# A change to a kernel

A Trainium2 kernel in raw Bass. Each change is traced through the code before it is run; then its result is given, and at the end why.

## The inputs

From the reference program:

~~~python
D_MODEL = 1024
BATCH = 1
SEQ = 2048
DEPTH = 1
HEAD_DIM = 64
ATTN_WIDTH = D_MODEL // 2
N_HEADS = ATTN_WIDTH // HEAD_DIM
N_KV_HEADS = 2
KV_GROUP = N_HEADS // N_KV_HEADS
KV_WIDTH = N_KV_HEADS * HEAD_DIM
WINDOW = 128
ATTN_BLOCK = 128
ROPE_THETA = 10000.0
NEG_INF = -1e30
LRU_WIDTH = D_MODEL - ATTN_WIDTH
LRU_BLOCKS = 8
LRU_BLOCK_DIM = LRU_WIDTH // LRU_BLOCKS
CONV_WIDTH = 4
LRU_C = 8.0
MIX_WIDTH = ATTN_WIDTH + LRU_WIDTH
IN_WIDTH = ATTN_WIDTH + 2 * KV_WIDTH + 2 * LRU_WIDTH
N_EXPERTS = 64
TOP_K = 8
N_GROUPS = 8
TOPK_GROUPS = 4
D_EXPERT = D_MODEL // 4
ROUTED_SCALE = 2.5
MOE_BLOCK = 128
ALPHA = (2.0 * DEPTH) ** 0.25
BETA = (8.0 * DEPTH) ** -0.25
NORM_EPS = 1e-5
kernel_name = "hymba_swa_rglru_moe_deepnorm"
_drawn_inputs = setup_inputs
def setup_inputs(seed: int = 0) -> dict:
    key = jax.random.key(seed)
    ks = jax.random.split(key, 32)
    L = DEPTH
    f32 = jnp.float32
    def nrm(k, shape, scale):
        return jax.random.normal(k, shape, f32) * scale
    u = jax.random.uniform(ks[8], (L, LRU_WIDTH), f32, minval=0.9, maxval=0.999)
    s = u ** (1.0 / LRU_C)
    lam = jnp.log(s) - jnp.log1p(-s)
    return {
        "x": nrm(ks[0], (BATCH, SEQ, D_MODEL), 1.0),
        "w_in": nrm(ks[1], (L, D_MODEL, IN_WIDTH), D_MODEL ** -0.5),
        "conv_w": nrm(ks[2], (L, CONV_WIDTH, LRU_WIDTH), CONV_WIDTH ** -0.5),
        "conv_b": nrm(ks[3], (L, LRU_WIDTH), 0.02),
        "w_rg": nrm(ks[4], (L, LRU_BLOCKS, LRU_BLOCK_DIM, LRU_BLOCK_DIM), LRU_BLOCK_DIM ** -0.5),
        "b_rg": nrm(ks[5], (L, LRU_WIDTH), 0.02),
        "w_ig": nrm(ks[6], (L, LRU_BLOCKS, LRU_BLOCK_DIM, LRU_BLOCK_DIM), LRU_BLOCK_DIM ** -0.5),
        "b_ig": nrm(ks[7], (L, LRU_WIDTH), 0.02),
        "lam": lam,
        "sinks": nrm(ks[9], (L, N_HEADS), 0.5),
        "g_attn": 1.0 + nrm(ks[10], (L, ATTN_WIDTH), 0.02),
        "g_lru": 1.0 + nrm(ks[11], (L, LRU_WIDTH), 0.02),
        "w_out": nrm(ks[12], (L, MIX_WIDTH, D_MODEL), MIX_WIDTH ** -0.5 * BETA),
        "ln1_g": 1.0 + nrm(ks[13], (L, D_MODEL), 0.02),
        "ln1_b": nrm(ks[14], (L, D_MODEL), 0.02),
        "w_router": nrm(ks[15], (L, D_MODEL, N_EXPERTS), D_MODEL ** -0.5),
        "e_bias": nrm(ks[16], (L, N_EXPERTS), 0.01),
        "w_gate": nrm(ks[17], (L, N_EXPERTS, D_MODEL, D_EXPERT), D_MODEL ** -0.5),
        "w_up": nrm(ks[18], (L, N_EXPERTS, D_MODEL, D_EXPERT), D_MODEL ** -0.5),
        "w_down": nrm(ks[19], (L, N_EXPERTS, D_EXPERT, D_MODEL), D_EXPERT ** -0.5 * BETA),
        "ws_gate": nrm(ks[20], (L, D_MODEL, D_EXPERT), D_MODEL ** -0.5),
        "ws_up": nrm(ks[21], (L, D_MODEL, D_EXPERT), D_MODEL ** -0.5),
        "ws_down": nrm(ks[22], (L, D_EXPERT, D_MODEL), D_EXPERT ** -0.5 * BETA),
        "ln2_g": 1.0 + nrm(ks[23], (L, D_MODEL), 0.02),
        "ln2_b": nrm(ks[24], (L, D_MODEL), 0.02),
    }
def setup_inputs(seed=0):
    import zlib
    import numpy as np
    out = dict(_drawn_inputs(seed))
    spreads = {}
    factors = {'b_rg': 4.924, 'b_ig': 4.215, 'sinks': 4.88, 'ln2_g': 2.912, 'ln2_b': 2.849}
    for name, (base, spread) in spreads.items():
        noise = np.random.default_rng([zlib.crc32(name.encode()), seed]).standard_normal(out[name].shape)
        drawn = base * np.exp(spread * noise) if base else spread * noise
        out[name] = __import__('jax').numpy.asarray(drawn.astype(out[name].dtype))
    for name, factor in factors.items():
        out[name] = (out[name] * factor).astype(out[name].dtype)
    return out
~~~

## The kernel

This version passes the check below. Parts that the changes do not touch are left out, as marked.

~~~python
from contextlib import ExitStack
import numpy as np
import concourse.bass as bass
from concourse import mybir
P = 128
D = 1024
SEQ = 2048
TILES = SEQ // P
KC = D // P
HD = 64
HEADS = 8
KVH = 2
ATT = 512
LRU = 512
LC = LRU // P
TAPS = 4
IN_W = 1792
Q_COL, KV_COL, XR_COL, YG_COL = 0, 512, 768, 1280
GROUP = 4
GT = GROUP * P
GROUPS = TILES // GROUP
EXPERTS = 64
TOP_K = 8
EGROUPS = 8
EG_SIZE = EXPERTS // EGROUPS
TOPK_GROUPS = 4
FE = 256
ROUTED_SCALE = 2.5
BLOCKS = SEQ * TOP_K // P + EXPERTS
QUADS = 4
QP = P // QUADS
PIECE = (D + EXPERTS) // QUADS
WIDE = PIECE + EXPERTS // QUADS
ROWS = SEQ + P
ALPHA = 2.0 ** 0.25
EPS = 1e-5
NEG = -1e30
LRU_C = 8.0
W_SLOTS = 2
# ... lines 40 to 45 stand in the diff
WORDS = BLOCKS + AHEAD
NEXT_BIT, RANK_BIT, FIRST_BIT = 6, 12, 19
F = mybir.dt.float32
FR = mybir.dt.float32r
I32 = mybir.dt.int32
U32 = mybir.dt.uint32
ALU = mybir.AluOpType
ACT = mybir.ActivationFunctionType
AX = mybir.AxisListType
def carry_wait(eng, passed):
    eng.sem_inc(passed, 1)
class Bank:
    def __init__(self, ctx, nc, name, shape, sem):
        self.tile = ctx.enter_context(nc.psum_tensor(name, shape, F))
        self.full = sem(name + "_full")
# ... lines 61 to 73 left out
def bcast(ap, axis, n):
    pairs = [list(x) for x in ap.ap]
    pairs.insert(axis, [0, n])
    return bass.AP(tensor=ap.tensor, offset=ap.offset, ap=pairs)
def wo_view(raw_gu):
    return raw_gu[:].rearrange("p s k n -> p (s k n)").rearrange("p (k n) -> p k n", n=D)
def mixed_view(raw_d, n):
    return raw_d[:, 0, n, :].rearrange("p (k n) -> p k n", k=KC)
def mixer(nc, x, w_in, conv_w, conv_b, w_rg, b_rg, w_ig, b_ig, lam, sinks, g_attn, g_lru,
          ident, ident_h, cos_h, sin_h, mask_h, maskf_h, split_d, mixed, ssa, ssl,
          w_out, raw_gu, raw_d, wo_hi, wo_lo, shared, early):
    wo_in, wohi_s, wolo_s, mixed_in = early
    spent = []
    with ExitStack() as ctx:
        def sb(name, shape, dt=F):
            return ctx.enter_context(nc.sbuf_tensor(name, shape, dt))
        def sem(name):
            spent.append(nc.alloc_semaphore(name=name))
# ... lines 92 to 104 left out
        rows = sb("rows", [(TAPS + 5) * LC, P])
# ... lines 106 to 109 left out
        sp = sb("sp", [P, 8, LC])
# ... lines 111 to 120 left out
        V = sb("V", [P, GROUP + 1, P])
# ... lines 122 to 125 left out
        mx, nm, ds, es, den, dtot, rden = (small[:, i, :] for i in range(7))
# ... lines 127 to 141 left out
        T = {name: Use(psT[k % 2]) for k, name in enumerate(names)}
# ... lines 143 to 169 left out
        def raw_pieces(b):
            c = b % LC
            if b < LC:
                return [(slice(4 * h, 4 * h + 4), raw_xr[h](slice(0, 4), c)) for h in range(2)]
            if c < 2:
                return [(slice(0, KC), raw_yg01[:, :, c * P:(c + 1) * P])]
            return [(slice(4 * h, 4 * h + 4), raw_yg23[h][:, :, (c - 2) * P:(c - 1) * P]) for h in range(2)]
# ... lines 177 to 227 left out
        def _(sp_):
# ... lines 229 to 245 left out
            def load_wo(q):
                dst = wo_view(raw_gu)[:, 2 * q:2 * q + 2, :]
                if q >= 2:
                    sp_.dma_start(dst, w_out[0, 2 * q * P:(2 * q + 2) * P, :].rearrange("(k p) n -> p k n", p=P)).then_inc(wo_in[q], 16)
                    return
                for j in range(KVH):
                    rows = w_out[0, j * ATT // KVH:(j + 1) * ATT // KVH, :].rearrange("(c d) n -> d c n", d=HD)
                    sp_.dma_start(dst[j * HD:(j + 1) * HD], rows[:, 2 * q:2 * q + 2, :]).then_inc(wo_in[q], 16)
# ... lines 254 to 261 left out
            for h, t_ in enumerate((RG, IG)):
# ... lines 263 to 317 left out
            for n in range(2):
                sp_.dma_start(mixed_view(raw_d, n), mixed[n]).then_inc(mixed_in[n], 16)
# ... lines 320 to 363 left out
        def _(act):
            with nc.allow_non_contiguous_dma("small constants"):
                act.dma_start(lamc, lam[0].rearrange("(c p) -> p c", p=P)).then_inc(ident_lam_in, 16)
                act.dma_start(rows[0:TAPS * LC, :], conv_w[0].rearrange("k (c p) -> (k c) p", p=P)).then_inc(rows_in, 16)
                for i, v in ((0, conv_b), (1, b_rg), (2, b_ig), (4, g_lru)):
                    at = (TAPS + i) * LC
                    act.dma_start(rows[at:at + LC, :], v[0].rearrange("(c p) -> c p", p=P)).then_inc(rows_in, 16)
                at = (TAPS + 3) * LC
                for j in range(KVH):
                    act.dma_start(rows[at:at + LC, j * HD:(j + 1) * HD],
# ... lines 374 to 411 left out
            def sigmoid(name, dst, bias, c, g):
# ... lines 413 to 418 left out
                nc.scalar.activation(dst[:, c, :], u.tile[:], ACT.Sigmoid, bias=bias[:, c:c + 1]).then_inc(u.bank.done, 1)
# ... lines 420 to 454 left out
            def exps(i):
                act.wait_ge(ds_s, i + 1)
                nc.scalar.activation(es, ds, ACT.Exp)
# ... lines 458 to 553 left out
            for c in range(KC):
                act.wait_ge(wo_in[c // 2], 32 if c < 4 else 16)
                nc.scalar.activation(wo_hi[:, c, :], wo_view(raw_gu)[:, c, :], ACT.Copy).then_inc(wohi_s, 1)
            square_o(TILES - 1)
        @block.vector
        def _(dve):
            def low_x(t, g):
                u = T["x", t, g]
                dve.wait_ge(xhi_s, GROUP * g + t + 1)
                at = slice(t * P, (t + 1) * P)
                nc.vector.tensor_tensor(xT[1][:, :, at], u.tile[:], xT[0][:, :, at], ALU.subtract).then_inc(u.bank.done, 1)
# ... lines 565 to 569 left out
            def low_qkv():
                for n in range(4):
                    raw, cols = (raw_q, slice(0, KV_COL)) if n < 2 else (raw_kv, slice(KV_COL, XR_COL))
                    ks = slice(4 * (n % 2), 4 * (n % 2) + 4)
# ... lines 574 to 626 left out
            def gate(c, g):
# ... lines 628 to 633 left out
            def rope_part(part, i):
# ... lines 635 to 645 left out
                last = nc.vector.tensor_tensor(r1[:, :, 1, :], v[:, :, 0, :], s1, ALU.mult)
                if part:
                    if i % GROUP == GROUP - 1:
                        nc.vector.tensor_copy(V[:, 0, :], u.tile[:, P:2 * P])
                    last = nc.vector.tensor_copy(V[:, i % GROUP + 1, :], u.tile[:, P:2 * P])
                last.then_inc(u.bank.done, 1)
# ... lines 652 to 668 left out
            def scores_max(i):
# ... lines 670 to 677 left out
                nc.vector.tensor_tensor(ds, nm, nsink[:], ALU.subtract).then_inc(ds_s, 1)
# ... lines 679 to 709 left out
            for g in range(GROUPS):
# ... lines 711 to 779 left out
                if g < GROUPS - 1:
                    for c in range(LC):
                        gate(c, g)
            scan(GROUPS - 1, range(2, LC))
            divide(TILES - 1)
            for c in range(LC):
                gate(c, GROUPS - 1)
# ... lines 787 to 791 left out
            for c in range(WO_EARLY):
                dve.wait_ge(wohi_s, c + 1)
                nc.vector.tensor_tensor(wo_lo[:, c, :], wo_view(raw_gu)[:, c, :], wo_hi[:, c, :],
# ... lines 795 to 797 left out
        def _(pe):
# ... lines 799 to 825 left out
            def qkv(i):
                t = i % GROUP
                for name, col, n, pieces in (("q", Q_COL, ATT, 2), ("kv", KV_COL, 2 * P, 4)):
# ... lines 829 to 832 left out
                    for p, (w, x_, k) in enumerate(passes):
# ... lines 834 to 924 left out
            def turn_rows():
# ... lines 926 to 929 left out
                nc.tensor.transpose(u.tile[:, 0, 0:n], rows[:], ident[0:n, 0:n]).then_inc(u.bank.full, 1)
# ... lines 931 to 967 left out
class Step:
    def __init__(self, turn, k):
        self.n, self.turn, self.slot = turn * 2 + k, turn + k // 2, k % 2
    def next(self):
        return Step(self.turn, 1) if self.slot == 0 else Step(self.turn, 2)
    def wait(self, eng, sem, behind=0, per=1, of=None):
        eng.wait_ge(sem, (self.n + 1 - behind) * per + ((of - per) if of else 0))
# ... lines 975 to 977 left out
    def wait_slot(self, eng, sems, behind=0, per=1):
        eng.wait_ge(sems[self.slot], (self.turn + 1 - behind) * per)
def nothing(s):
    pass
def two_deep(eng, steps, head, tail):
# ... lines 983 to 995 left out
    last = steps // 2 - 1
    both(Step(last, 1), Step(last, 0))
    for f in tails:
        f(Step(last, 1))
def loads_ahead(eng, steps, load, store, last_store=None):
    load(Step(0, 0))
    with eng.Fori(0, steps // 2 - 2) as i:
        for k in range(2):
            load(Step(i, k + 1))
            store(Step(i, k))
    turn = steps // 2 - 2
    load(Step(turn, 1))
    for n in range(4):
        (store if n < 2 or last_store is None else last_store)(Step(turn, n))
def output_and_route(nc, passed, x, w_out, ln1_g, ln1_b, w_router, e_bias, ident, before_h, mixed, ssa, ssl,
                     htab, hT_d, mask, cum, raw_gu, raw_d, wo_hi, wo_lo, early, prefetch, row_out, hT_out, wt_out, acc, kept_out, spent, ahead, load_consts):
    wohi_s, wolo_s, mixed_in = early[1:]
    s_hi, s_lo, psG, psA, shared_in, hi_s, lo_s, first_in, gu_s = ahead
# ... lines 1014 to 1016 left out
    with ExitStack() as ctx:
        def sb(name, shape, dt=F):
            return ctx.enter_context(nc.sbuf_tensor(name, shape, dt))
        def ps(name, shape):
            return ctx.enter_context(nc.psum_tensor(name, shape, F))
        def sem(name):
            used_up.append(nc.alloc_semaphore(name=name))
            return used_up[-1]
        wo = wo_view(raw_gu)
        wr = sb("wrouter", [P, KC, EXPERTS])
        before = sb("before", [P, EGROUPS, EGROUPS])
# ... lines 1028 to 1033 left out
        mT = [mixed_view(raw_d, i) for i in range(2)]
# ... lines 1035 to 1166 left out
        def _(act):
# ... lines 1168 to 1191 left out
            def split_high(c):
                if c == 0:
                    act.wait_ge(shared_in, 16 * 3)
                nc.scalar.activation(s_hi[:, 2 * c:2 * c + 2, :], raw_gu[:, 1, 2 * c:2 * c + 2, :], ACT.Copy).then_inc(hi_s, 1)
# ... lines 1196 to 1218 left out
        def _(dve):
# ... lines 1220 to 1261 left out
            def group_scores(r):
# ... lines 1263 to 1267 left out
                for i in range(w):
                    at = slice(i * EGROUPS, (i + 1) * EGROUPS)
                    last = nc.vector.tensor_tensor(sel[:, at, :, :], bcast(s[:, at, :], 2, 2), bcast(b, 2, 2), ALU.add)
                link(last)
                first = sel[:, 0:G, 0, :]
                partner = bass.AP(tensor=first.tensor, offset=first.offset + 1,
# ... lines 1274 to 1285 left out
            def allowed(r):
# ... lines 1287 to 1292 left out
                for i in range(w):
                    last = nc.vector.max(top[:, i, :], msel[:, i, :])
                link(last)
                for i in range(w):
                    last = nc.vector.match_replace(out=rep[:, i, :], in_to_replace=top[:, i, :], in_values=msel[:, i, :],
                                                   imm_value=4 * NEG)
                link(last)
# ... lines 1300 to 1312 left out
            def split_low(c):
                dve.wait_ge(hi_s, c + 1)
                nc.vector.tensor_tensor(s_lo[:, 2 * c:2 * c + 2, :], raw_gu[:, 1, 2 * c:2 * c + 2, :], s_hi[:, 2 * c:2 * c + 2, :],
# ... lines 1316 to 1356 left out
        def _(pe):
            passes = ((mT_hi, wo_hi), (mT_hi, wo_lo), (mT_lo, wo_hi))
            def half(n, acc, k0, hf):
                for part, (left, right) in enumerate(passes):
# ... lines 1361 to 1375 left out
            def first_tile():
                pe.wait_ge(mhi_s, 1)
                for part, (left, right) in enumerate(passes):
# ... lines 1379 to 1433 left out
def gather_pieces(nc, htab, to, at, done):
    for g in range(QUADS):
        nc.gpsimd.indirect_dma_start(out=to[:, g, 0:PIECE], out_offset=None, in_=htab.rearrange("r a w -> (r a) w"),
                                     in_offset=bass.IndirectOffsetOnAxis(ap=at[:, g:g + 1], axis=0)).then_inc(done, 16)
def place_and_share(nc, ident, consts, place_in, mask, cum, dpf, dbf, table, n_turns, idx, pidx, tails_s, xg, gi, gi_s, x_in,
                    shared_in, raw_gu, raw_d, htab, hT_d, acc, prefetch_first, prefetch_second, row_out, hT_out, wt_out, kept_out, acc_out, spent, ahead, first_weights):
    s_hi, s_lo, psG, psO, _, _, _, _, gu_s = ahead
    trif, iota, token, blockno = consts
    hT, hT_hi, hT_lo, away, split, guhi_s, gulo_s, loaded = first_weights
# ... lines 1443 to 1445 left out
    with ExitStack() as ctx:
        def sb(name, shape, dt=F):
            return ctx.enter_context(nc.sbuf_tensor(name, shape, dt))
        def ps(name, shape):
            return ctx.enter_context(nc.psum_tensor(name, shape, F))
        def sem(name):
            return ctx.enter_context(nc.semaphore(name))
# ... lines 1453 to 1480 left out
        be = sb("be", [P, 4, 2])
# ... lines 1482 to 1526 left out
        d_pieces = [(raw_d[:, 1, c, :], s_d[:, 0, c, :], s_d[:, 1, c, :]) for c in range(FE // P)]
        PIECES = len(d_pieces)
        block = ctx.enter_context(nc.Block())
        halves = (slice(0, KC // 2), slice(KC // 2, KC))
# ... lines 1531 to 1593 left out
        def _(act):
# ... lines 1595 to 1610 left out
            def places(n):
                if compared(n):
                    act.wait_ge(away_s, n // 3 + 1)
                else:
# ... lines 1615 to 1619 left out
                    for k in range(TOP_K):
                        last = nc.scalar.activation(away[n % 2][:, k, :], iota[:, 0:P], ACT.Abs, scale=-1.0, bias=dpf[:, n, k:k + 1])
                    last.then_inc(abs_s, 1)
# ... lines 1623 to 1628 left out
                    nc.scalar.activation(OP[n % RING][:], away[n % 2][:], ACT.Relu, scale=token[:, TILES + n:TILES + n + 1],
                                         bias=token[:, n:n + 1]).then_inc(hotp_s, 1)
            high(2)
            for k in range(2):
                act.wait_ge(wt_out[k], 16 * TILES // 2)
            silu(0)
            for raw, hi, lo in d_pieces:
                nc.scalar.activation(hi, raw, ACT.Copy).then_inc(shared_hi_s, 1)
            for n in range(EARLY):
                if n + 1 < EARLY:
                    silu(n + 1)
                high_HT(n)
                if n + 3 < EARLY:
                    high(n + 3)
# ... lines 1643 to 1650 stand in the diff
                for t in dispatched(n):
                    places(t)
                if n == EARLY - 3:
                    for t in dispatched(n + 1):
                        places(t)
        @block.vector
        def _(dve):
            done = [0]
            def link(ins):
                done[0] += 1
                ins.then_inc(seq, 1)
                dve.wait_ge(seq, done[0])
            def low(n):
                dve.wait_ge(hThi_s, n - DONE + 1)
# ... lines 1665 to 1693 left out
            def positions():
# ... lines 1695 to 1698 left out
                for n in range(TILES):
                    last = nc.vector.max(d8[:, n, :], dm[:, n, :])
                link(last)
# ... lines 1702 to 1716 left out
            def indices():
# ... lines 1718 to 1724 left out
                for a in range(QUADS):
                    for g in range(QUADS):
                        last = nc.vector.tensor_scalar(pidx[a * QP:(a + 1) * QP, :, g], idx[g * QP:(g + 1) * QP, :], float(QUADS), float(a),
                                                       ALU.mult, ALU.add)
                last.then_inc(idx_s, 1)
# ... lines 1730 to 1745 left out
            def codes():
# ... lines 1747 to 1749 left out
                at = be[:, 0, :]
                for q, bit in ((1, RANK_BIT), (2, NEXT_BIT)):
                    link(nc.vector.scalar_tensor_tensor(out=be[:, 0, :], in0=be[:, q, :], scalar=float(1 << bit), in1=at,
                                                        op0=ALU.mult, op1=ALU.add))
                nc.vector.scalar_tensor_tensor(out=code[:], in0=be[:, 3, :], scalar=float(1 << FIRST_BIT), in1=at,
# ... lines 1755 to 1762 left out
            def split_low(pieces, first):
                for n, (raw, hi, lo) in enumerate(pieces):
# ... lines 1765 to 1786 left out
            for n in range(EARLY):
# ... lines 1788 to 1796 left out
                if n == EARLY - 2:
                    indices()
                    dve.wait_ge(guhi_s, 1)
                    nc.vector.tensor_tensor(split[:, 1, halves[0], :], raw_gu[:, 0, halves[0], :], split[:, 0, halves[0], :],
# ... lines 1801 to 1814 left out
        def _(pe):
            pe.wait_ge(cast_s, 3)
            nc.tensor.matmul(psC[:, 0:EXPERTS], ones[:], cumb[:, TILES, :], start=True, stop=True).then_inc(count_s, 1)
            def row_ranks():
                pe.wait_ge(tri_s, 1)
                for hf in range(2):
                    t8 = slice(hf * 8, hf * 8 + 8)
# ... lines 1822 to 1855 left out
            def down(n):
# ... lines 1857 to 1862 left out
                for hf in range(2):
                    for part, (left, right) in enumerate(((HT_hi, 0), (HT_hi, 1), (HT_lo, 0))):
# ... lines 1865 to 1874 left out
            row_ranks()
            turn_H(0)
            gate_up(2, (0, 1, 2))
            down(0)
            for n in range(1, EARLY):
                turn_H(n)
                if n + 2 < EARLY:
                    gate_up(n + 2, (0,))
                    down(n)
                    gate_up(n + 2, (1, 2))
                for t in dispatched(n):
                    dispatch(t)
                if n == EARLY - 2:
                    nc.tensor.matmul(psD[:, 0:BLOCKS], zr[:, 0:P], zr[:], start=False, stop=True, skip_group_check=True).then_inc(disp_s, 1)
# ... lines 1889 to 1898 stand in the diff
        def sb(name, shape, dt=F):
            return ctx.enter_context(nc.sbuf_tensor(name, shape, dt))
        def ps(name, shape):
            return ctx.enter_context(nc.psum_tensor(name, shape, F))
        def sem(name):
            return ctx.enter_context(nc.semaphore(name))
        HALF = KC // 2
        gu_hi, gu_lo = gu[:, :, 0], gu[:, :, 1]
        sb("gap5", [P, 112])
        d_hi = sb("d_hi", [P, 2, FE // P, D], FR)
        d_lo = sb("d_lo", [P, 2, FE // P, D], FR)
        xT_hi = [sb(f"xT_hi{i}", [P, KC, P], FR) for i in range(2)]
        xT_lo = [sb(f"xT_lo{i}", [P, KC, P], FR) for i in range(2)]
        xF = [sb(f"xF{i}", [P, KC + 1, P]) for i in range(2)]
# ... lines 1913 to 1921 left out
        gate_in, up_in, down_in = loaded
# ... lines 1923 to 1940 left out
        def load(eng, ap, high):
            _, v = nc.values_load_multi_w_load_instructions(
                ap, engines=[eng.engine], min_val=0, max_val=high,
                skip_runtime_bounds_check_because="the tables hold block counts and expert numbers clamped on the chip")
# ... lines 1945 to 1947 left out
        class Entry:
# ... lines 1949 to 1957 left out
            def slot(self):
# ... lines 1959 to 1961 left out
        def entries(eng, first, n):
            ap = table[0:1, first:first + n] if isinstance(first, int) else table[0:1, bass.ds(first, n)]
            return [Entry(v) for v in load(eng, ap, (1 << FIRST_BIT + 1) - 1)]
        GU_SPLITS = 2
        def parts(raw, slot):
            def piece(t, at, k):
                return t[:, bass.ds(at, 1) if not isinstance(at, int) else slice(at, at + 1), k, :].rearrange("p a k n -> p (a k) n")
            for t, hi, lo, k in ((wgu, gu_hi, gu_lo, slice(0, HALF)), (wgu, gu_hi, gu_lo, slice(HALF, KC)),
                                 (wd, d_hi, d_lo, slice(0, FE // P))):
                yield piece(t, raw, k), piece(hi, slot, k), piece(lo, slot, k)
        def when_first(eng, entry, body):
            with eng.If(entry.first() > 0):
                body()
            with eng.Else():
                eng.sem_inc(passed, 1)
        def steps(i):
            for n in range(TURN):
                s = Step(i * (TURN // 2) + n // 2, n % 2)
                yield n, s, n % 2
        def turns(eng, body):
            nt = eng.value_load(n_turns[0:1, 0:1], min_val=0, max_val=BLOCKS // TURN)
            with eng.Fori(0, BLOCKS // TURN // BUNCH) as j:
                with eng.If(j * BUNCH < nt):
                    with eng.Fori(0, BUNCH) as q:
                        i = j * BUNCH + q
                        with eng.If(i < nt):
                            body(i)
                        with eng.Else():
                            eng.sem_inc(passed, 1)
                with eng.Else():
                    eng.sem_inc(passed, 1)
            return nt
        @block.sync
        def _(sp):
            with sp.Fori(0, EXPERTS // W_SLOTS - 1) as i:
# ... lines 1997 to 2002 stand in the diff
                            sp.wait_ge(dlo_s, before)
# ... lines 2004 to 2013 stand in the diff
                carry_wait(sp, passed)
# ... lines 2015 to 2022 stand in the diff
                pool.wait_ge(turned_s, b - 1)
                nc.gpsimd.tensor_copy(gi[b % 2][:], pidx[:, b, :]).then_inc(gi_s, 1)
                pool.wait_ge(gi_s, b + 1)
                gather_pieces(nc, htab, xg[b % 2], gi[b % 2], x_in[b % 2])
            for k in range(2):
                pool.wait_ge(acc_out[k], 16 * EARLY // 2)
            def body(i):
                for n, s, k in steps(i):
                    pool.wait_ge(next_gi_s, s.n + 1)
                    carry_wait(pool, passed)
                    gather_pieces(nc, htab, xg[k], gi[k], x_in[k])
                    s.wait(pool, si_s)
                    s.wait(pool, y_s)
                    pool.wait_ge(added[1 - k], (s.turn + k) * 16)
                    carry_wait(pool, passed)
                    nc.gpsimd.indirect_dma_start(out=acc, out_offset=bass.IndirectOffsetOnAxis(ap=si[k][:, 0:1], axis=0),
# ... lines 2039 to 2042 left out
            carry_wait(pool, passed)
        @block.scalar
        def _(act):
            def high_x(nth, slot):
                act.wait_ge(turned_s, nth)
                nc.scalar.activation(xT_hi[slot][:], xF[slot][:, 0:KC, :], ACT.Copy).then_inc(xhi_s, 1)
            def gather_index(b, slot):
                act.wait_ge(turned_s, b - 1)
                carry_wait(act, passed)
                nc.scalar.activation(gi[slot][:], pidx[:, bass.ds(b, 1), :].rearrange("p a g -> p (a g)"), ACT.Copy).then_inc(next_gi_s, 1)
            def scatter_index(s, k):
                act.wait_ge(added[k], s.turn * 16)
                carry_wait(act, passed)
                nc.scalar.activation(si[k][:], idx[:, bass.ds(s.n, 1)], ACT.Copy).then_inc(si_s, 1)
            def high(src, dst, done):
# ... lines 2058 to 2077 stand in the diff
                    high(src, hi, dhi_s)
            def silu(nth, slot, products):
                act.wait_ge(gu_s, nth)
                if products is not None:
                    act.wait_ge(H_s, products)
                nc.scalar.activation(sg[:], psG[slot][:, 0:FE], ACT.Silu).then_inc(silu_s, 1)
            high(*pieces[2][0:2], dhi_s)
            when_first(act, block0, lambda: split_gate_up(block0, None))
            silu(1, 0, None)
            high_x(2, 1)
            when_first(act, block0, lambda: split_down(block0, None))
            when_first(act, block1, lambda: split_gate_up(block1, 1))
            def body(i):
                nexts = entries(act, i * TURN + 1, TURN + 1)
                for n, s, k in steps(i):
# ... lines 2093 to 2104 left out
        def _(dve):
            def turn_x(slot, gathered, ahead):
                dve.wait_ge(x_in[slot], gathered * 16 * QUADS)
                if ahead is not None:
                    dve.wait_ge(wturn_s, ahead)
                    dve.wait_ge(xhi_s, ahead)
                carry_wait(dve, passed)
                nc.vector.transpose(xF[slot][:, 0:KC, :].rearrange("p c (g j) -> p c g j", g=QUADS),
                                    xg[slot][:, :, 0:D // QUADS].rearrange("p g (i c) -> p c g i", c=KC))
                nc.vector.transpose(xF[slot][:, KC, :].rearrange("p (g j) -> p g j", g=QUADS),
                                    xg[slot][:, :, D // QUADS:WIDE]).then_inc(turned_s, 1)
            def low_x(nth, slot):
                dve.wait_ge(xhi_s, nth)
                nc.vector.tensor_tensor(xT_lo[slot][:], xF[slot][:, 0:KC, :], xT_hi[slot][:], ALU.subtract).then_inc(xlo_s, 1)
            def low(n, src, hi, dst):
                nc.vector.tensor_tensor(dst, src, hi, ALU.subtract).then_inc(dlo_s if n == 2 else gulo_s, 1)
            block0, block1 = entries(dve, 0, 2)
            pieces = list(parts(0, 1))
            def split_first(n):
                dve.wait_ge(*((dhi_s, 1) if n == 2 else (guhi_s, n + 1)))
                carry_wait(dve, passed)
                low(n, *pieces[n])
            def split(entry, n):
                raw = within(entry.next() & 1, 0, 1)
                src, hi, lo = list(parts(raw, 1 - entry.slot()))[n]
# ... lines 2130 to 2133 left out
                carry_wait(dve, passed)
                low(n, src, hi, lo)
            def pair_weight(entry, nth, slot):
                dve.wait_ge(wturn_s, nth)
                carry_wait(dve, passed)
                nc.vector.tensor_copy(pairw[slot][:], psW[:, bass.ds(entry.column(), 1)]).then_inc(pairw_s, 1)
            def product(nth, slot):
# ... lines 2141 to 2144 left out
                nc.vector.scalar_tensor_tensor(out=H[slot][:], in0=psG[slot][:, FE:2 * FE], scalar=pairw[slot][:],
# ... lines 2146 to 2179 left out
        def _(pe):
            def turn_weights(nth, slot):
# ... lines 2182 to 2184 left out
                carry_wait(pe, passed)
                nc.tensor.transpose(psW[:], xF[slot][:, KC, :], ident[:]).then_inc(wturn_s, 1)
            def gate_up_high(nth, slot, entry):
# ... lines 2188 to 2191 left out
                w = entry.slot()
                carry_wait(pe, passed)
                for n, right in enumerate((gu_hi, gu_lo)):
                    for c in range(KC):
                        nc.tensor.matmul(psG[slot][:], xT_hi[slot][:, c, :],
                                         right[:, bass.ds(w, 1), c, :].rearrange("p a n -> p (a n)"),
                                         start=(n == 0 and c == 0), stop=False)
            def gate_up_low(nth, slot, entry):
                pe.wait_ge(xlo_s, nth)
                w = entry.slot()
                carry_wait(pe, passed)
                for c in range(KC):
                    m = nc.tensor.matmul(psG[slot][:], xT_lo[slot][:, c, :],
                                         gu_hi[:, bass.ds(w, 1), c, :].rearrange("p a n -> p (a n)"),
                                         start=False, stop=(c == KC - 1))
                m.then_inc(gu_s, 1)
            def turn_H(slot):
                for c in range(2):
                    m = nc.tensor.transpose(psH[:, c * P:(c + 1) * P], H[slot][:, c * P:(c + 1) * P], ident[:])
# ... lines 2211 to 2219 left out
            def body(i):
                words = entries(pe, i * TURN, TURN + 2)
                for n, s, k in steps(i):
                    w, r = words[n].slot(), words[n].rank()
# ... lines 2224 to 2226 left out
                    carry_wait(pe, passed)
                    s.wait(pe, HThi_s)
                    carry_wait(pe, passed)
                    for h in range(2):
                        for part, (left, right) in enumerate(((HT_hi, d_hi), (HT_hi, d_lo), (HT_lo, d_hi))):
                            if h == 0 and part == 2:
                                s.wait(pe, HTlo_s)
                                carry_wait(pe, passed)
                            for c in range(2):
                                m = nc.tensor.matmul(psY[:, h, :], left[:, c, :],
                                                     right[:, bass.ds(w, 1), c, h * 512:(h + 1) * 512].rearrange("p a n -> p (a n)"),
# ... lines 2238 to 2242 left out
                    carry_wait(pe, passed)
# ... lines 2244 to 2247 left out
def late_view(raw_gu, raw_d, i):
    if i < 4:
        return raw_gu[:, 1, 2 * i:2 * i + 2, :].rearrange("p a b -> p (a b)").rearrange("p (k n) -> p k n", k=KC)
    return raw_d[:, 1, i - 4, :].rearrange("p (k n) -> p k n", k=KC)
def share_and_norm(nc, passed, ident, ln2_g, ln2_b, hT_d, acc, out, raw_gu, raw_d, shared_in, hT_in, n_turns, added):
    LATE = TILES - EARLY
    with ExitStack() as ctx:
        def sb(name, shape, dt=F):
            return ctx.enter_context(nc.sbuf_tensor(name, shape, dt))
        def ps(name, shape):
            return ctx.enter_context(nc.psum_tensor(name, shape, F))
        def sem(name):
            return ctx.enter_context(nc.semaphore(name))
        s_gu = sb("s_gu6", [P, 2, KC, 2 * FE], FR)
        s_d = sb("s_d6", [P, 2, FE // P, D], FR)
        hT = [late_view(raw_gu, raw_d, i) for i in range(HT_AHEAD)]
# ... lines 2264 to 2316 left out
        gu_pieces = [(raw_gu[:, 0, 2 * c:2 * c + 2, :], s_gu[:, 0, 2 * c:2 * c + 2, :], s_gu[:, 1, 2 * c:2 * c + 2, :]) for c in range(KC // 2)]
        d_pieces = [(raw_d[:, 0, c, :], s_d[:, 0, c, :], s_d[:, 1, c, :]) for c in range(FE // P)]
# ... lines 2319 to 2334 left out
        def _(sp):
# ... lines 2336 to 2347 left out
            for k in range(2):
                sp.wait_ge(added[k], nt * (16 * TURN // 2))
                carry_wait(sp, passed)
# ... lines 2351 to 2362 left out
        def _(pool):
# ... lines 2364 to 2373 left out
            def at(t):
                return slice(t, t + 1)
            def factors(t):
                link(nc.gpsimd.tensor_tensor(rstd[:, at(t)], ve[:, at(t)], nhalf[:], ALU.pow))
                nc.gpsimd.tensor_tensor(nmr[:, at(t)], nmean[:, at(t)], rstd[:, at(t)], ALU.mult).then_inc(factor_s, 1)
            def own_factors(t):
                pool.wait_ge(stat_s, 3 * own.index(t) + 3)
                nc.gpsimd.tensor_scalar(nmean[:, at(t)], mv[:, t, 0:1], -1.0, None, ALU.mult)
                link(nc.gpsimd.tensor_scalar(ve[:, at(t)], mv[:, t, 1:2], EPS, None, ALU.add))
                factors(t)
            def mean(t):
                pool.wait_ge(total_s, other.index(t) + 1)
                nc.gpsimd.tensor_scalar(nmean[:, at(t)], total[:, at(t)], -1.0 / D, None, ALU.mult).then_inc(nmean_s, 1)
            def other_factors(t):
                pool.wait_ge(square_s, other.index(t) + 1)
                pool.wait_ge(nmean_s, other.index(t) + 1)
                link(nc.gpsimd.tensor_scalar(ve[:, at(t)], square[:, at(t)], 1.0 / D, EPS, ALU.mult, ALU.add))
                factors(t)
            def last_factor(t):
                pool.wait_ge(stat_s, 3 * own.index(t) + 3)
                link(nc.gpsimd.tensor_scalar(ve[:, at(t)], mv[:, t, 1:2], EPS, None, ALU.add))
                nc.gpsimd.tensor_tensor(rstd[:, at(t)], ve[:, at(t)], nhalf[:], ALU.pow).then_inc(last_s, 1)
# ... lines 2396 to 2471 left out
        def _(dve):
            def split_low(pieces, first):
                for n, (raw, hi, lo) in enumerate(pieces):
# ... lines 2475 to 2552 left out
        def _(pe):
# ... lines 2554 to 2581 left out
            def down(n):
# ... lines 2583 to 2588 left out
                for hf in range(2):
                    for part, (left, right) in enumerate(((HT_hi, 0), (HT_hi, 1), (HT_lo, 0))):
# ... lines 2591 to 2599 left out
            for n in range(EARLY, TILES):
# ... lines 2601 to 2603 left out
                down(n)
                if n + 2 < TILES:
                    gate_up(n + 2, (1, 2))
def decoder_layer(nc, x, w_in, conv_w, conv_b, w_rg, b_rg, w_ig, b_ig, lam, sinks, g_attn, g_lru, w_out,
                  ln1_g, ln1_b, w_router, e_bias, w_gate, w_up, w_down, ws_gate, ws_up, ws_down, ln2_g, ln2_b,
# ... lines 2609 to 2614 left out
    with ExitStack() as ctx:
        def sb(name, shape, dt=F):
            return ctx.enter_context(nc.sbuf_tensor(name, shape, dt))
# ... lines 2618 to 2623 left out
        passed = ctx.enter_context(nc.semaphore("passed"))
        with ExitStack() as under:
            def sbu(name, shape, dt, side):
                return under.enter_context(nc.sbuf_tensor(name, shape, dt, side=side))
# ... lines 2628 to 2630 left out
            sbu("gap_right", [P, 96], F, "right")
            A = sbu("A", [P, LC, GT], F, "right")
            wqkv_lo = sbu("wqkv_lo", [P, KC, XR_COL], FR, "right")
            xT = [sbu(f"xT_{n}", [P, KC, GT], FR, "right") for n in ("hi", "lo")]
        shared = ([wqkv_hi, wqkv_lo], wring, xT, IG, A)
        with ExitStack() as under:
            raw_gu_lo = sbu("raw_gu_lo", [P, W_SLOTS, KC, 2 * FE], FR, "left")
        raw_gu = sb("raw_gu", [P, W_SLOTS, KC, 2 * FE])
        raw_d = sb("raw_d", [P, W_SLOTS, FE // P, D])
        early = ([ctx.enter_context(nc.semaphore(f"wo_in{i}")) for i in range(KC // 2)],
                 ctx.enter_context(nc.semaphore("wohi_s")), ctx.enter_context(nc.semaphore("wolo_s")),
                 [ctx.enter_context(nc.semaphore(f"mixed_in{i}")) for i in range(2)])
        out_weights = ExitStack()
        out_weights.enter_context(nc.sbuf_tensor("gap_wo", [P, 96], F, side="right"))
        wo_hi, wo_lo = (out_weights.enter_context(nc.sbuf_tensor(n, [P, KC, D], FR, side="right")) for n in ("wo_hi", "wo_lo"))
# ... lines 2646 to 2652 stand in the diff
        added = [ctx.enter_context(nc.semaphore(f"added{i}")) for i in range(2)]
        row_out = [ctx.enter_context(nc.semaphore(f"row_out{i}")) for i in range(2)]
        hT_out = [ctx.enter_context(nc.semaphore(f"hT_out{i}")) for i in range(2)]
        wt_out = [ctx.enter_context(nc.semaphore(f"wt_out{i}")) for i in range(2)]
        shared_hi_s = ctx.enter_context(nc.semaphore("ahead_hi_s"))
        shared_lo_s = ctx.enter_context(nc.semaphore("ahead_lo_s"))
        first_in = [ctx.enter_context(nc.semaphore(f"first_in{i}")) for i in range(2)]
        shared_gu_s = ctx.enter_context(nc.semaphore("shared_gu_s"))
        def prefetch_shared(eng):
            load_expert(eng, *(w.unsqueeze(1) for w in (ws_gate, ws_up, ws_down)), 0, 1, raw_gu, raw_d, [shared_in] * 3)
        def prefetch_shared_again(eng):
            load_expert(eng, *(w.unsqueeze(1) for w in (ws_gate, ws_up, ws_down)), 0, 0, raw_gu, raw_d, [shared_in] * 3)
        def prefetch_hT(eng):
# ... lines 2666 to 2676 stand in the diff
            def sbr(name, shape):
                return routing.enter_context(nc.sbuf_tensor(name, shape, F))
            s_hi = routing.enter_context(nc.sbuf_tensor("s_hi", [P, KC, 2 * FE], FR))
            mask = sbr("mask", [P, TILES, EXPERTS])
            cum = sbr("cum", [P, TILES + 1, EXPERTS])
            dpf = sbr("dpf", [P, TILES, TOP_K])
            dbf = sbr("dbf", [P, TILES, TOP_K])
            consts = (sbr("trif", [P, P]), sbr("iota", [P, BLOCKS]), sbr("token", [P, 2 * TILES]), sbr("blockno", [P, 2]))
            psG0 = routing.enter_context(nc.psum_tensor("psG0", [P, 2 * FE], F))
            psO = routing.enter_context(nc.psum_tensor("psO", [P, 2, 512], F))
            ahead = (s_hi, raw_gu_lo[:, 1], [psG0[:], psO[:, 0, :]], psO, shared_in, shared_hi_s, shared_lo_s, first_in, shared_gu_s)
            def load_consts(eng):
                trif, iota, token, blockno = consts
                eng.dma_start(trif[:], tri_h[:, 0, :]).then_inc(place_in, 16)
# ... lines 2691 to 2694 left out
            spent = output_and_route(nc, passed, x, w_out, ln1_g, ln1_b, w_router, e_bias, ident, before_h, mixed,
                             ssa[:], ssl[:], htab, hT_d, mask, cum, raw_gu, raw_d, wo_hi, wo_lo, early, prefetch_shared,
                             row_out, hT_out, wt_out, acc, kept_out, spent, ahead, load_consts)
# ... lines 2698 to 2700 left out
            pidx = gathered.enter_context(nc.sbuf_tensor("pidx", [P, WORDS, QUADS], I32, side="right"))
            gathered.enter_context(nc.sbuf_tensor("gap_gu", [P, 64], F, side="right"))
            tails_s = gathered.enter_context(nc.semaphore("tails_s"))
            gi_s = gathered.enter_context(nc.semaphore("gi_s"))
            x_in = [gathered.enter_context(nc.semaphore(f"xg_in{i}")) for i in range(2)]
# ... lines 2706 to 2713 left out
            first_split.enter_context(nc.sbuf_tensor("held_half", [P, 2, KC, 2 * FE], FR, side="right"))
            guhi_s = gathered.enter_context(nc.semaphore("guhi_s"))
            gulo_s = gathered.enter_context(nc.semaphore("gulo_s"))
            acc_out = [gathered.enter_context(nc.semaphore(f"acc_out{i}")) for i in range(2)]
            place_and_share(nc, ident, consts, place_in, mask, cum, dpf, dbf, table, n_turns, idx, pidx, tails_s, xg, gi, gi_s, x_in,
                            shared_in, raw_gu, raw_d, htab, hT_d, acc, prefetch_first, prefetch_second, row_out, hT_out, wt_out, kept_out, acc_out, spent, ahead,
                            (hT4, hT4_hi, hT4_lo, away4, gu[:, 1], guhi_s, gulo_s, loaded))
        first_split.close()
        gathered.enter_context(nc.sbuf_tensor("held_whole", [P, 2, 2, KC, 2 * FE], FR, side="right"))
        y = [sb(f"y5_{i}", [P, D]) for i in range(2)]
        si = [sb(f"si{i}", [P, 1], I32) for i in range(2)]
        experts(nc, passed, w_gate, w_up, w_down, ident, htab, acc, table, n_turns, idx, pidx, tails_s, xg, gi, gi_s, x_in, acc_out, gu, guhi_s, gulo_s, raw_gu, raw_d,
                loaded, y, si, added,
                prefetch_shared_again, prefetch_hT)
        gathered.close()
        share_and_norm(nc, passed, ident, ln2_g, ln2_b, hT_d, acc, out, raw_gu, raw_d, shared_in, hT_in, n_turns, added)
# ... lines 2730 to 2749 left out
_INS = ["x", "w_in", "conv_w", "conv_b", "w_rg", "b_rg", "w_ig", "b_ig", "lam", "sinks", "g_attn", "g_lru", "w_out",
        "ln1_g", "ln1_b", "w_router", "e_bias", "w_gate", "w_up", "w_down", "ws_gate", "ws_up", "ws_down",
        "ln2_g", "ln2_b"]
_OUTS = [((1, SEQ, D), "float32")]
def kernel(**inputs):
# ... lines 2755 to 2761 left out
    for name in _INS + list(consts):
        a = _np.ascontiguousarray(inputs[name] if name in inputs else consts[name])
        arrays[f"in_{name}_dram"] = a
        args.append(nc.dram_tensor(f"in_{name}_dram", a.shape, _mybir.dt.from_np(a.dtype), kind="ExternalInput").ap())
    for i, (shape, dtype) in enumerate(_OUTS):
        dt = _mybir.dt.from_np(_np.dtype(dtype))
        args.append(nc.dram_tensor(f"out_{i}_dram", shape, dt, kind="ExternalOutput").ap())
# ... lines 2769 to 2772 left out
~~~

## The check

Each version is built for the chip and then run in the instruction-level simulator with its race detector on. The run must end, and the outputs must be finite and agree with the reference within bounds. A version can fail by a data race, a semaphore race, a deadlock, NaN or inf, wrong values, a read of memory that it has not written, or a refusal by the build. The simulator fills memory that was never written with NaN and refuses most reads of bytes that still belong to an earlier tile. The race detector takes semaphore waits and drains, with what follows from them, as order. Queue order serves between TensorE's matmuls and transposes, except in the row-tile case below; on another engine it does not order a compute instruction's write after an earlier compute instruction's read, whatever the distance. It also counts as data races, when nothing orders them, two engines on one PSUM bank and 32-partition quadrant, reads included; two matmuls from different row tiles of one tiling mode into one bank and quadrant; and two Pool instructions in which different Q7 cores both read or both write the same 16 partitions, the cores being counted from each operand's start partition. A wait on an engine's compute instruction covers its earlier compute instructions. Most reads of SBUF or PSUM bytes last written under another tensor's name are refused, padding included.

## Change 1, to the kernel above

~~~diff
--- before.py
+++ after.py
@@ -40,6 +40,7 @@
 AHEAD = 4
 EARLY = 8
 HT_AHEAD = 6
+GU_PARTS, D_PARTS = 4, 2
 TURN = 2
 BUNCH = 8
 WO_EARLY = 2
@@ -1643,8 +1644,9 @@
                 if n == EARLY - 2:
                     act.wait_ge(gu_s, EARLY)
                     act.wait_ge(disp_s, TILES)
-                    act.wait_ge(loaded[0], 16)
-                    act.wait_ge(loaded[1], 16)
+                    for w in range(2):
+                        for p in range(2):
+                            act.wait_ge(loaded[w][p], 16 * GU_PARTS // 2)
                     for at in halves:
                         nc.scalar.activation(split[:, 0, at, :], raw_gu[:, 0, at, :], ACT.Copy).then_inc(guhi_s, 1)
                     continue
@@ -1889,10 +1891,21 @@
                     table_row()
                 if n + 2 >= EARLY:
                     down(n)
-def load_expert(eng, w_gate, w_up, w_down, expert, slot, wgu, wd, loaded, by_run=False):
-    for w, sm, dst in zip((w_gate, w_up, w_down), loaded, (wgu[:, slot, :, 0:FE], wgu[:, slot, :, FE:], wd[:, slot])):
-        rows = "(p k) n -> p k n" if by_run and w is not w_down else "(k p) n -> p k n"
-        eng.dma_start(dst, w[0, expert].rearrange(rows, p=P)).then_inc(sm, 16)
+def weight_parts(w, dst, down, by_run=False):
+    n = D_PARTS if down else GU_PARTS
+    each = (FE // P if down else KC) // n
+    rows = w.rearrange("a (p k) n -> p (a k) n" if by_run and not down else "a (k p) n -> p (a k) n", p=P)
+    for q in range(n):
+        at = slice(q * each, (q + 1) * each)
+        yield dst[:, at, :], rows[:, at, :]
+def load_expert(eng, w_gate, w_up, w_down, expert, slot, wgu, wd, loaded, in_parts=False):
+    gate, up = wgu[:, slot, :, 0:FE], wgu[:, slot, :, FE:]
+    for w, sm, dst in zip((w_gate, w_up, w_down), loaded, (gate, up, wd[:, slot])):
+        if in_parts:
+            for q, (to, rows) in enumerate(weight_parts(w[0, expert:expert + 1], dst, w is w_down, by_run=True)):
+                eng.dma_start(to, rows).then_inc(sm[q % 2], 16)
+        else:
+            eng.dma_start(dst, w[0, expert].rearrange("(k p) n -> p k n", p=P)).then_inc(sm, 16)
 def experts(nc, passed, w_gate, w_up, w_down, ident, htab, acc, table, n_turns, idx, pidx, tails_s, xg, gi, gi_s, x_in, acc_out, gu, guhi_s, gulo_s, wgu, wd, loaded, y, si, added,
             prefetch_shared, prefetch_hT):
     with ExitStack() as ctx:
@@ -1997,6 +2010,7 @@
                 for s in range(W_SLOTS):
                     e = i * W_SLOTS + W_SLOTS + s
                     before = sp.value_load(table[0:1, bass.ds(e + WORDS, 1)], min_val=0, max_val=EXPERTS)
+                    ahead = [(down_in, D_PARTS, e - 1, q) for q in range(D_PARTS - 2, D_PARTS)]
                     for w, sm, dst in ((w_gate, gate_in, wgu[:, s, :, 0:FE]), (w_up, up_in, wgu[:, s, :, FE:]),
                                        (w_down, down_in, wd[:, s])):
                         if sm is down_in:
@@ -2004,10 +2018,13 @@
                         else:
                             sp.wait_ge(gulo_s, 2 * before)
                         carry_wait(sp, passed)
-                        sp.wait_ge(sm, e * 16)
-                        carry_wait(sp, passed)
-                        rows = "a (k p) n -> p (a k) n" if sm is down_in else "a (p k) n -> p (a k) n"
-                        sp.dma_start(dst, w[0, bass.ds(e, 1)].rearrange(rows, p=P)).then_inc(sm, 16)
+                        n = D_PARTS if sm is down_in else GU_PARTS
+                        for q, (to, rows) in enumerate(weight_parts(w[0, bass.ds(e, 1)], dst, sm is down_in, by_run=True)):
+                            last, of, load, part = ahead.pop(0)
+                            sp.wait_ge(last[q % 2], load * (16 * of // 2) + 16 * (part // 2 + 1))
+                            carry_wait(sp, passed)
+                            sp.dma_start(to, rows).then_inc(sm[q % 2], 16)
+                            ahead.append((sm, n, e, q))
             for s, prefetch in enumerate((prefetch_shared, prefetch_hT)):
                 before = sp.value_load(table[0:1, WORDS + EXPERTS + s:WORDS + EXPERTS + s + 1], min_val=0, max_val=EXPERTS)
                 sp.wait_ge(dlo_s, before)
@@ -2015,8 +2032,9 @@
                 sp.wait_ge(gulo_s, 2 * before)
                 carry_wait(sp, passed)
                 prefetch(sp)
-            for sm in (gate_in, up_in, down_in):
-                sp.wait_ge(sm, 16 * EXPERTS)
+            for sm, parts_ in ((gate_in, GU_PARTS), (up_in, GU_PARTS), (down_in, D_PARTS)):
+                for p in range(2):
+                    sp.wait_ge(sm[p], 16 * parts_ // 2 * EXPERTS)
         @block.gpsimd
         def _(pool):
             for b in range(2, AHEAD):
@@ -2058,20 +2076,23 @@
                 carry_wait(act, passed)
                 nc.scalar.activation(dst, src, ACT.Copy).then_inc(done, 1)
             block0, block1 = entries(act, 0, 2)
-            act.wait_ge(down_in, 16)
+            for p in range(2):
+                act.wait_ge(down_in[p], 16 * D_PARTS // 2)
             pieces = list(parts(0, 1))
             high_x(1, 0)
             def split_gate_up(entry, before):
                 e = entry.next()
-                act.wait_ge(gate_in, e * 16 + 16)
-                act.wait_ge(up_in, e * 16 + 16)
+                for p in range(2):
+                    act.wait_ge(gate_in[p], (e + 1) * (16 * GU_PARTS // 2))
+                    act.wait_ge(up_in[p], (e + 1) * (16 * GU_PARTS // 2))
                 if before is not None:
                     act.wait_ge(gu_s, before)
                 for src, hi, lo in list(parts(within(e & 1, 0, 1), 1 - entry.slot()))[0:2]:
                     high(src, hi, guhi_s)
             def split_down(entry, before):
                 e = entry.next()
-                act.wait_ge(down_in, e * 16 + 16)
+                for p in range(2):
+                    act.wait_ge(down_in[p], (e + 1) * (16 * D_PARTS // 2))
                 if before is not None:
                     act.wait_ge(yps_s[1], before)
                 for src, hi, lo in list(parts(within(e & 1, 0, 1), 1 - entry.slot()))[2:]:
@@ -2646,7 +2667,7 @@
         spent = mixer(nc, x, w_in, conv_w, conv_b, w_rg, b_rg, w_ig, b_ig, lam, sinks, g_attn, g_lru,
               ident, ident_h, cos_h, sin_h, mask_h, maskf_h, split_d, mixed, ssa, ssl,
               w_out, raw_gu, raw_d, wo_hi, wo_lo, shared, early)
-        loaded = [ctx.enter_context(nc.semaphore(n)) for n in ("gate_in", "up_in", "down_in")]
+        loaded = [[ctx.enter_context(nc.semaphore(f"{n}{p}")) for p in range(2)] for n in ("gate_in", "up_in", "down_in")]
         shared_in = ctx.enter_context(nc.semaphore("shared_in"))
         hT_in = [ctx.enter_context(nc.semaphore(f"hT6_in{i}")) for i in range(HT_AHEAD)]
         kept_out = [ctx.enter_context(nc.semaphore(f"kept_out{i}")) for i in range(2)]
@@ -2666,11 +2687,12 @@
             for i in range(HT_AHEAD):
                 eng.dma_start(late_view(raw_gu, raw_d, i), hT_d[EARLY + i]).then_inc(hT_in[i], 16)
         def prefetch_first(eng):
-            load_expert(eng, w_gate, w_up, w_down, 0, 0, raw_gu, raw_d, loaded, by_run=True)
+            load_expert(eng, w_gate, w_up, w_down, 0, 0, raw_gu, raw_d, loaded, in_parts=True)
         def prefetch_second(eng):
-            for sm in loaded:
-                eng.wait_ge(sm, 16)
-            load_expert(eng, w_gate, w_up, w_down, 1, 1, raw_gu, raw_d, loaded, by_run=True)
+            for sm, n in zip(loaded, (GU_PARTS, GU_PARTS, D_PARTS)):
+                for p in range(2):
+                    eng.wait_ge(sm[p], 16 * n // 2)
+            load_expert(eng, w_gate, w_up, w_down, 1, 1, raw_gu, raw_d, loaded, in_parts=True)
         place_in = ctx.enter_context(nc.semaphore("place_in"))
         gathered = ExitStack()
         with ExitStack() as routing:
~~~

### Trace

1. Hunks in the diff's order.
- Constants `GU_PARTS, D_PARTS = 4, 2`.
- Scalar's early split waits on four semaphores, `loaded[w][p]`, at 32.
- `weight_parts` and `load_expert`: each gate or up matrix goes in four DMAs and each down matrix in two, with part q on `sm[q % 2]`.
- Sync's loop in `experts`: a list `ahead` of two entries replaces the per-matrix wait `sp.wait_ge(sm, e * 16)`.
- Sync's closing waits cover both halves of each pair.
- Scalar's start, `split_gate_up` and `split_down` wait on both halves.
- `loaded` becomes three pairs of semaphores.
- `prefetch_first` and `prefetch_second` load in parts. The second first waits for the whole of expert 0.

2. Shapes in `weight_parts`. For gate and up, `each` is 8 // 4 = 2, so `at` is 0:2, 2:4, 4:6 and 6:8. `dst` is `wgu[:, slot, :, 0:FE]`, shape [128, 8, 256], and `dst[:, at, :]` is [128, 2, 256]. The rows "a (p k) n -> p (a k) n" give [128, 8, 256] with a = 1, sliced the same way. For down, `each` is 2 // 2 = 1 and both sides are [128, 1, 1024]. Every k index is written once. The partition is dim 0 on the SBUF side and the innermost run is contiguous (256 or 1024 floats).

3. Does the contraction order stay the same? Prefetched experts used `by_run=True` before and pass it now. The loop used "(p k)" for gate and up and "(k p)" for down, and `by_run and not down` picks the same. The shared expert takes the else branch with "(k p)", as under the old default, on `[shared_in] * 3`. The values loaded are unchanged.

4. Totals per expert. On `gate_in[0]`, q = 0 and q = 2 add 32; on `gate_in[1]`, q = 1 and q = 3 add 32. `up_in` is alike. Each `down_in[p]` gets 16. Scalar waits for (e + 1) * 32 and (e + 1) * 16. Sync's last waits are 32 * 64 = 2048 and 16 * 64 = 1024, while 64 experts give exactly those. No wait exceeds what is posted.

5. Steady trip, e = 10. `ahead` starts as down parts 0 and 1 of expert 9.
- Gate q = 0 waits `down_in[0]` >= 9 * 16 + 16 = 160; q = 1 waits `down_in[1]` >= 160.
- Gate q = 2 pops gate part 0 and waits `gate_in[0]` >= 320 + 16 = 336. Gate q = 3 waits the same on `gate_in[1]`.
- Up q = 0 pops gate part 2 and waits `gate_in[0]` >= 352; up q = 1 waits `gate_in[1]` >= 352.
- Up q = 2 and 3 wait `up_in` >= 336; down q = 0 and 1 wait `up_in` >= 352.

Each semaphore has at most one DMA in flight. When expert 11's gate part 0 is issued, Sync has already seen `gate_in[0]` at 352 during expert 10, so Scalar's wait for 352 is met by a fixed set. This order holds from one loop trip to the next. The last trip, e = 63, has the same form and needs no successor.

6. Does the first trip inherit that property? Expert 0: `prefetch_first` posts all ten parts, two of them in flight on each gate and up semaphore. `prefetch_second` waits `eng.wait_ge(sm[p], 16 * n // 2)`, hence 32, 32, 32, 32, 16 and 16, so all of expert 0 has landed before expert 1 is issued. Scalar's waits for 32 on `loaded[0]` and `loaded[1]`, and its first wait for `down_in[p]` at 16, are therefore fed by expert 0 alone. That boundary is sound.

7. Expert 1 next. `prefetch_second` issues its gate, up and down parts with no wait between them. `gate_in[0]` is to go from 32 to 64, `up_in[0]` from 32 to 64, `down_in[0]` from 16 to 32.

Sync at i = 0, s = 0 has e = 2. It waits `gulo_s` >= 2 * before, then for gate q = 0 pops (down_in, 2, 1, 0) and waits `down_in[0]` >= 16 + 16 = 32. It then issues part 0 of expert 2 on `gate_in[0]`. The deleted `sp.wait_ge(sm, e * 16)` demanded `gate_in` >= 32, which in the old units was all of expert 1's gate. Nothing printed in the new version demands `gate_in[0]` >= 64 there.

8. Does completion of down imply completion of gate? By the Trainium skill's DMA page, completion is not FIFO per issuing engine, and DMAs through the same engine and queue are not ordered for writes; only the completion semaphore at its full count orders them. Expert 1's down on `down_in[0]` may thus be complete with its gate parts pending. The first trip is not closed by this.

9. Does `gulo_s` supply the order? Raw slot 0 held expert 0. Its two splits into `split` follow `loaded` at 32, expert 0 only, and `split_first` finishes the low halves. For expert 0's slot the wait needs those subtractions. Expert 1's `split_gate_up` is the instruction that waits for `gate_in[p]` >= 64, and it raises `guhi_s`, on which Vector's subtractions for a later pair of `gulo_s` increments wait. Reusing slot 0 does not require that later pair. How `before` is computed is left out, but in its role as the release count for the reused slot it does not call for expert 1's `split_gate_up`.

10. Consequence. Scalar, in `split_gate_up(block0, None)` with e = 1, waits `gate_in[0]` >= 64. Pending increments are expert 1's parts 0 and 2 (32 together) and expert 2's part 0 (16). A mixture of their per-engine +1s can reach 64 while some of expert 1's bytes are still absent. The same page warns of two DMAs in flight sharing one semaphore in just this way. `gate_in[1]` has the same shape through q = 1. Up is exposed too: expert 2's up q = 0 waits `gate_in[0]` >= 96, which proves gate parts 0 and 2 but says nothing of expert 1's `up_in[0]`. Down is covered, since both its parts for expert 1 are waited for.

11. Other places. Raw slot 0 is written by expert 2 while expert 1 sits in slot 1, so the new DMAs do not overlap each other's bytes. Sync still waits `dlo_s` before down, and `gulo_s` before gate and up. Three more semaphores are allocated; the total is not printed. No SBUF is added.

12. Weighing. Shapes, totals and steady-state rotation hold. The weak spot is the handover from prefetch to loop: removing `sp.wait_ge(sm, e * 16)` leaves expert 1's gate and up increments unordered with expert 2's on the same semaphores, while Scalar waits on their sum. Left-out Sync lines in `place_and_share` could hold a wait, but none is printed. The forecast is a semaphore race, met on `gate_in0` at the value 64, ahead of any stale read that it would permit.

Verdict before the run: it fails with a semaphore race (chance of passing: 27 in 100).

### Result

The version passed the check. It also gave the right result on a Trainium2 chip.

## Why change 1 passed

A near version failed with a semaphore race:

~~~text
SemaphoreRace: SP (I-8325) waits for semaphore $172 gate_in >= 144, which can be met by SP (I-8312) (incremented it to 144) and also by SP (I-8321) (incremented it to 160): on hardware the wait may pass after either.
~~~

From that version to this one (the hunks that bear on the fault; 5 others are left out):

~~~diff
--- before.py
+++ after.py
@@ -1902,6 +1903,6 @@
     for w, sm, dst in zip((w_gate, w_up, w_down), loaded, (gate, up, wd[:, slot])):
         if in_parts:
-            for to, rows in weight_parts(w[0, expert:expert + 1], dst, w is w_down, by_run=True):
-                eng.dma_start(to, rows).then_inc(sm, 16)
+            for q, (to, rows) in enumerate(weight_parts(w[0, expert:expert + 1], dst, w is w_down, by_run=True)):
+                eng.dma_start(to, rows).then_inc(sm[q % 2], 16)
         else:
             eng.dma_start(dst, w[0, expert].rearrange("(k p) n -> p k n", p=P)).then_inc(sm, 16)
@@ -2010,5 +2011,5 @@
                     e = i * W_SLOTS + W_SLOTS + s
                     before = sp.value_load(table[0:1, bass.ds(e + WORDS, 1)], min_val=0, max_val=EXPERTS)
-                    ahead = (down_in, D_PARTS, e, 0)
+                    ahead = [(down_in, D_PARTS, e - 1, q) for q in range(D_PARTS - 2, D_PARTS)]
                     for w, sm, dst in ((w_gate, gate_in, wgu[:, s, :, 0:FE]), (w_up, up_in, wgu[:, s, :, FE:]),
                                        (w_down, down_in, wd[:, s])):
@@ -2020,9 +2021,9 @@
                         n = D_PARTS if sm is down_in else GU_PARTS
                         for q, (to, rows) in enumerate(weight_parts(w[0, bass.ds(e, 1)], dst, sm is down_in, by_run=True)):
-                            last, of, loads, part = ahead
-                            sp.wait_ge(last, loads * (16 * of) + 16 * (part - 1))
+                            last, of, load, part = ahead.pop(0)
+                            sp.wait_ge(last[q % 2], load * (16 * of // 2) + 16 * (part // 2 + 1))
                             carry_wait(sp, passed)
-                            sp.dma_start(to, rows).then_inc(sm, 16)
-                            ahead = (sm, n, e, q + 1)
+                            sp.dma_start(to, rows).then_inc(sm[q % 2], 16)
+                            ahead.append((sm, n, e, q))
             for s, prefetch in enumerate((prefetch_shared, prefetch_hT)):
                 before = sp.value_load(table[0:1, WORDS + EXPERTS + s:WORDS + EXPERTS + s + 1], min_val=0, max_val=EXPERTS)
@@ -2663,5 +2668,5 @@
               ident, ident_h, cos_h, sin_h, mask_h, maskf_h, split_d, mixed, ssa, ssl,
               w_out, raw_gu, raw_d, wo_hi, wo_lo, shared, early)
-        loaded = [ctx.enter_context(nc.semaphore(n)) for n in ("gate_in", "up_in", "down_in")]
+        loaded = [[ctx.enter_context(nc.semaphore(f"{n}{p}")) for p in range(2)] for n in ("gate_in", "up_in", "down_in")]
         shared_in = ctx.enter_context(nc.semaphore("shared_in"))
         hT_in = [ctx.enter_context(nc.semaphore(f"hT6_in{i}")) for i in range(HT_AHEAD)]
~~~

The risky place is the rotation of parts. The near version put all parts of a matrix on one semaphore: for e = 2, q = 2 it waited `loads * (16 * of) + 16 * (part - 1)` = 128 + 16 = 144 on `gate_in`. Part 0 (to 144) and part 1 (to 160) could both be in flight, which is exactly the pair I-8312 and I-8321.

Now `.then_inc(sm[q % 2], 16)` puts neighbouring parts on different semaphores. For e = 2, q = 2 the wait is `gate_in[0]` >= 64 + 32 - 16 = 80, written in code as `load * (16 * of // 2) + 16 * (part // 2 + 1)` = 64 + 16. Only part 0 can supply that last 16, and part 2 is issued after it.

The handover from expert 1 holds too. Gate part 0 of expert 2 waits `down_in[0]` >= 32. The Trainium skill's DMA page says that an engine's semaphore increment lands only after every earlier write from that engine, across queues. With 128 partitions outermost on both sides, every part uses k = 16. So a full down count likely implies that expert 1's earlier gate and up parts have landed. The checker's pass is consistent with this, but no message names it. A safe rule for DMAs that share a semaphore is that, at any intermediate wait, each increment that the wait does not count is ordered after the wait or after the increments that it counts; it fits the skill page's warning of two DMAs in flight sharing one semaphore, and the message.

The trace in hindsight. The forecast was wrong. Step 8 went wrong: it took "completion is not FIFO per issuing engine" as general and concluded that `down_in[0]` says nothing of the gate parts. The page's case is a later k = 1 DMA beside an earlier k = 16 one. Here `weight_parts` gives 128 partitions outermost on both sides, so k = 16 each time, and a strongly ordered increment on each of the 16 engines follows that engine's earlier writes. That was never checked against the shapes, although step 2 had them.

Step 10 built its mixture of increments on this. It needed expert 2's part 0 to be issued while expert 1's gate parts were pending, which the full count on `down_in[0]` likely excludes. Its claim that `up_in[0]` is exposed falls for the same reason. The forecast and verdict in step 12 rest on step 10. The rotation in step 5 was counted correctly and closes the near version's fault.

To carry over. When one DMA is cut into parts that share semaphores, check every intermediate wait for an uncounted increment on the same semaphore that is ordered neither after the wait nor after the increments that the wait counts. Before denying that a later DMA's full count covers earlier ones, work out k for both from their slowest dimensions.
